# A change to a kernel

A Trainium2 kernel in Tile for eight cores. Each change is traced through the code before it is run; then its result is given, and at the end why.

## The inputs

From the reference program:

~~~python
D_MODEL = 1024
BATCH = 1
SEQ = 128
DEPTH = 1
DEC_BATCH = 1
DEC_SEQ = 256
PAST_LEN = 128
GRID_W = 64
N_HEADS = 8
HEAD_DIM = 64
V_DIM = 2 * HEAD_DIM
AXIS_DIM = HEAD_DIM // 2
ROPE_THETA = 10000.0
N_FOURIER_GROUPS = 4
FOURIER_GROUP = D_MODEL // N_FOURIER_GROUPS
D_FF = 2816
N_EXPERTS = 8
TOP_K = 2
Q_BLOCK = 128
EPS = 1e-6
SUBLN_EPS = 1e-5
N_MOD = 6
LAMBDA_INIT_0 = 0.8 - 0.6 * math.exp(-0.3 * 0)
kernel_name = "hybrid_diffattn_fnet_prefix_diffusion_step"
F32 = jnp.float32
_drawn_inputs = setup_float32
def setup_float32(seed: int = 0) -> dict:
    key = jax.random.key(0)
    ks = iter(jax.random.split(key, 40))
    nrm = lambda shape, s: jax.random.normal(next(ks), shape, F32) * s
    gain = lambda n: 1.0 + 0.02 * jax.random.normal(next(ks), (n,), F32)
    d = D_MODEL
    inv_d = d ** -0.5
    return {
        "x_prompt": nrm((BATCH, SEQ, d), 1.0),
        "x_sample": nrm((DEC_BATCH, DEC_SEQ, d), 1.0),
        "c": nrm((DEC_BATCH, d), 1.0),
        "cache_k_0": nrm((DEC_BATCH, PAST_LEN, N_HEADS, 2 * HEAD_DIM), 1.0),
        "cache_v_0": nrm((DEC_BATCH, PAST_LEN, N_HEADS, V_DIM), 1.0),
        "c_ctx": nrm((d,), 1.0),
        "ada_w_0": nrm((d, N_MOD * d), 0.5 * inv_d),
        "ada_b_0": nrm((N_MOD * d,), 0.02),
        "norm1_g_0": gain(d),
        "norm2_g_0": gain(d),
        "w_qkv_0": nrm((d, 3 * N_HEADS * 2 * HEAD_DIM), inv_d),
        "lambda_q1_0": nrm((HEAD_DIM,), 0.1),
        "lambda_k1_0": nrm((HEAD_DIM,), 0.1),
        "lambda_q2_0": nrm((HEAD_DIM,), 0.1),
        "lambda_k2_0": nrm((HEAD_DIM,), 0.1),
        "subln_g_0": gain(V_DIM),
        "w_o_0": nrm((N_HEADS * V_DIM, d), inv_d),
        "w_gu_0": nrm((d, 2 * D_FF), inv_d),
        "w_down_0": nrm((D_FF, d), D_FF ** -0.5),
        "ada_w_1": nrm((d, N_MOD * d), 0.5 * inv_d),
        "ada_b_1": nrm((N_MOD * d,), 0.02),
        "norm1_g_1": gain(d),
        "norm2_g_1": gain(d),
        "w_fourier_1": nrm((d, d), inv_d),
        "w_router_1": nrm((d, N_EXPERTS), inv_d),
        "w_gu_e_1": nrm((N_EXPERTS, d, 2 * D_FF), inv_d),
        "w_down_e_1": nrm((N_EXPERTS, D_FF, d), D_FF ** -0.5),
        "final_norm_g": gain(d),
    }
def setup_float32(seed=0):
    import zlib
    import numpy as np
    out = dict(_drawn_inputs(seed))
    spreads = {}
    factors = {'norm1_g_0': 3.117,
     'norm2_g_0': 5.082,
     'lambda_k1_0': 3.571,
     'lambda_q2_0': 3.299,
     'lambda_k2_0': 4.447,
     'subln_g_0': 8.0,
     'norm1_g_1': 52.994,
     'norm2_g_1': 8.987,
     'final_norm_g': 9.599,
     'cache_k_0': 8.0,
     'cache_v_0': 8.0}
    for name, (base, spread) in spreads.items():
        noise = np.random.default_rng([zlib.crc32(name.encode()), seed]).standard_normal(out[name].shape)
        drawn = base * np.exp(spread * noise) if base else spread * noise
        out[name] = __import__('jax').numpy.asarray(drawn.astype(out[name].dtype))
    for name, factor in factors.items():
        out[name] = (out[name] * factor).astype(out[name].dtype)
    return out
def setup_inputs():
    return {k: jnp.asarray(v).astype(jnp.bfloat16) for k, v in setup_float32(0).items()}
~~~

## The kernel

This version passes the check below. Parts that the changes do not touch are left out, as marked.

~~~python
import math
import numpy as np
import concourse.bass as bass
from concourse import mybir
BF = mybir.dt.bfloat16
F32 = mybir.dt.float32
F16 = mybir.dt.float16
U32 = mybir.dt.uint32
I32 = mybir.dt.int32
AF = mybir.ActivationFunctionType
ALU = mybir.AluOpType
AX = mybir.AxisListType
# ... lines 13 to 30 left out
def _tables():
    rows = 4
    row = np.repeat(np.arange(rows), 64).astype(np.float64)
    col = np.tile(np.arange(64), rows).astype(np.float64)
# ... lines 35 to 61 left out
def kernel(tc, ins, outs):
    nc = tc.nc
    V, S, G, T = nc.vector, nc.scalar, nc.gpsimd, nc.tensor
    h16_np, f32_np = _tables()
    h16_d = nc.inline_tensor(h16_np, name="tab16")
    f32_d = nc.inline_tensor(f32_np, name="tab32")
    pid = nc.partition_id()
    with tc.sbuf_pool(name="sb", bufs=1) as pool, tc.psum_pool(name="pp", bufs=8) as pp:
        PAR = {mybir.EngineType.PE, mybir.EngineType.Activation, mybir.EngineType.DVE}
# ... lines 71 to 77 stand in the diff
                "sel5": "Y2", "e0r": "Y8", "lgr": "Y8"}
        def sb(shape, dt, name):
            tag = TAGS.get(name, name)
            return pool.tile(shape, dt, name=name, tag=tag)
        def scr(name, dt=F32):
            return pool.tile([128, 384 if dt == F32 else 768], dt, name=name, tag="f384", bufs=7)
        def ps(name):
            return pp.tile([128, 512], F32, name=name, tag="ps")
        def ps16(name):
            return pp.tile([128, 1024], F16, name=name, tag="ps")
        def psb(name):
            return pp.tile([128, 1024], BF, name=name, tag="ps")
# ... lines 90 to 95 left out
        def warm(n, gate=None, cols=512):
            p = ps("warm")
            lhs = wz[:, 0:128] if gate is None else gate
            for _ in range(n):
                T.matmul(p[:, 0:cols], lhs, wz[:, 0:cols], start=True, stop=True)
# ... lines 101 to 109 left out
        ada_sb = sb([128, 12288], BF, "ada")
        ada0, ada1 = ada_sb[:, 0:6144], ada_sb[:, 6144:12288]
# ... lines 112 to 130 left out
        I32T, O32 = tf[:, 0:128], tf[:, 128:256]
# ... lines 132 to 134 left out
        rope = [pool.tile([128, 512], F32, name=f"rope{t}", tag="sgm", bufs=2) for t in range(2)]
# ... lines 136 to 145 left out
        def load_small(anchor):
            def go_(o, i):
                after(nc.gpsimd.dma_start(out=o, in_=i), anchor)
            for i, nm in enumerate(("lambda_q1_0", "lambda_k1_0", "lambda_q2_0", "lambda_k2_0")):
                go_(lamv[:, i, :], ins[nm][:].rearrange("(o f) -> o f", o=1).broadcast_to([128, 64]))
# ... lines 151 to 164 left out
        wgu = sb([128, 8, 704], BF, "wgu")
# ... lines 166 to 169 left out
        def load(o, i, anchor):
            after(nc.sync.dma_start(out=o, in_=i), anchor)
        def load_base(anchor):
            load(wo[:], ins["w_o_0"][:, :].rearrange("(k p) n -> p k n", p=128), anchor)
            for h in range(3):
                load(ada1[:, 2048 * h:2048 * h + 2048], ins["ada_w_1"][:, 2048 * h:2048 * h + 2048], anchor)
            load(th2[:], h16_d[:, 256:2310], anchor)
            for j in range(2):
                load(wf[:, j, :, :], wfr[:, j], anchor)
            for u in range(2):
                for h in range(2):
                    load(wgu[:, 4 * h:4 * h + 4, 352 * u:352 * u + 352], wgr[:, 4 * h:4 * h + 4, bass.ds(pid * 352 + 2816 * u, 352)], anchor)
            load(wd[:, 0:2, :], ins["w_down_0"][0:256, :].rearrange("(k p) n -> p k n", p=128), anchor)
            load(wd[0:96, 2, :], ins["w_down_0"][256:352, :], anchor)
# ... lines 184 to 190 left out
        def load_experts(n, anchor):
            for _ in range(n):
# ... lines 193 to 195 left out
                if isinstance(p, int):
                    if p in (0, 12, 18):
                        h = (0, 12, 18).index(p)
                        wedt.append(sb([128, (12, 6, 4)[h], 1024], BF, ("wedA", "wedB", "wedC")[h]))
                    base = 0 if p < 12 else 12 if p < 18 else 18
                    load(wedt[-1][:, p - base:p - base + 2], edr[:, p:p + 2], anchor)
                else:
                    g, u, k = p
                    lo, hi = 512 * g, min(512 * g + 512, 2816)
                    if g >= len(weg):
                        weg.append(sb([128, 8, 2, hi - lo], BF, f"weg{g}"))
                    load(weg[g][:, 4 * k:4 * k + 4, u, :], egr[:, 4 * k:4 * k + 4, 2816 * u + lo:2816 * u + hi], anchor)
        def exchange(moves):
            with tc.collective(replica_groups=GROUPS, shared_outs=[m[0] for m in moves], sems=len(moves)) as cc:
                for sem, (dst, src, kind, pat) in zip(cc.sems, moves):
                    inc = cc.remote_dma_broadcast_einops(dst, src, remote_sem=sem, **{kind: pat})
                    cc.wait_inc(sem, inc, acquire=[dst])
        def gather(dst, src):
            return (dst, src, "repeat", "R p f -> S p R f")
        def alltoall(dst, src):
            return (dst, src, "rearrange", "R p S f -> S p R f")
        def rsqrt(out, in_):
            n = in_.shape[1]
            G.tensor_tensor(out=out, in0=in_, in1=nhalf[:, 0:n], op=ALU.pow)
        ec = sb([128, 2], F32, "ec")
        S.activation(ec[:], cT[:], AF.Exp, scale=-1.0)
        V.tensor_scalar(out=ec[:], in0=ec[:], scalar1=1.0, scalar2=None, op0=ALU.add)
        V.reciprocal(ec[:], ec[:])
        sc32 = sb([128, 2], F32, "sc32")
        V.tensor_tensor(out=sc32[:], in0=ec[:], in1=cT[:], op=ALU.mult)
        s4 = sb([128, 2, 2], F16, "s4")
        V.tensor_copy(s4[:, :, 0], sc32[:])
        V.tensor_tensor(out=s4[:, :, 1], in0=sc32[:], in1=s4[:, :, 0], op=ALU.subtract)
        def ada(wt, cols, pt, base):
            for n, c0 in enumerate(cols):
                T.matmul(pt[:, base + 4 * n:base + 4 * n + 4], wt[:, c0:c0 + 128], s4[:].rearrange("p c h -> p (c h)"), start=True, stop=True)
        warm(12)
        pa = ps("pa")
        ada(ada0, [128 * i for i in range(16)], pa, 0)
        e0s = sb([128, 32], F32, "e0s")
        anchor_e0 = V.tensor_reduce(out=e0s[:], in_=pa[:, 0:64].rearrange("p (n h) -> p n h", h=2), op=ALU.add, axis=AX.X)
# ... lines 237 to 242 left out
        for h in range(4):
# ... lines 244 to 247 left out
            dst = xTb[:, 2 * h:2 * h + 2, :].rearrange("p j n -> p (j n)")
            if h % 2:
                S.copy(dst, px[:, 0:768])
            else:
                V.tensor_copy(dst, px[:, 0:768])
# ... lines 253 to 258 left out
        V.tensor_reduce(out=m0[:].rearrange("p a b c -> p (a b c)"), in_=e0r[:].rearrange("p r f -> p f r"), op=ALU.add, axis=AX.X)
        V.tensor_tensor(out=m0[:].rearrange("p a b c -> p (a b) c"), in0=m0[:].rearrange("p a b c -> p (a b) c"),
                        in1=bT1[:, 0:16].unsqueeze(2).broadcast_to([128, 16, 2]), op=ALU.add)
        a1 = sb([128, 8, 2], F32, "a1")
        V.scalar_tensor_tensor(out=a1[:], in0=m0[:, 1], scalar=1.0, in1=bT1[:, 48:56].unsqueeze(2).broadcast_to([128, 8, 2]), op0=ALU.add, op1=ALU.mult)
        sh4 = sb([128, 8, 2, 2], F16, "sh4")
        V.tensor_copy(sh4[:, :, :, 0], m0[:, 0])
        V.tensor_tensor(out=sh4[:, :, :, 1], in0=m0[:, 0], in1=sh4[:, :, :, 0], op=ALU.subtract)
        hh = sb([128, 8, 384], F16, "hh")
        hl = sb([128, 8, 384], F16, "hl")
        pq = [ps(f"pq{t}") for t in range(3)]
        psw0 = ps("psw0")
        wqf = wqkv[:].rearrange("p k t n -> p k (t n)")
        def qkv(j, t):
            T.matmul(pq[t][:, 0:384], hh[:, j, 128 * t:128 * t + 128], wqf[:, j, :], start=(j == 0), stop=False, skip_group_check=True)
            return T.matmul(pq[t][:, 0:256], hl[:, j, 128 * t:128 * t + 128], wqf[:, j, 0:256], start=False, stop=(j == 7), skip_group_check=True)
        anchor_qkv = None
        for j in range(8):
            for st, lo, hi in STREAMS:
                if j in (2, 6):
                    V.tensor_scalar(out=hh[:, j, lo:hi], in0=xTb[:, j, lo:hi], scalar1=a1[:, j, st:st + 1], scalar2=None, op0=ALU.mult)
                else:
# ... lines 281 to 287 stand in the diff
        load_base(anchor_qkv)
        sq = sb([128, 1024], F32, "sq")
        ss0 = sb([128, 3], F32, "ss0")
        r0 = sb([128, 3], F32, "r0")
        for t in range(3):
            S.activation(sq[:], xt[:, t, :], AF.Square, accum_out=ss0[:, t:t + 1])
        V.tensor_scalar(out=r0[:], in0=ss0[:], scalar1=1.0 / 1024, scalar2=1e-6, op0=ALU.mult, op1=ALU.add)
        rsqrt(r0[:], r0[:])
        xT = pool.tile([128, 384], F32, name="xT", tag="res", bufs=2)
        G.tensor_copy(xT[:], xTb[:, bass.ds(pid, 1), :].rearrange("p o n -> p (o n)"))
# ... lines 298 to 308 left out
        of = sb([128, 3], F32, "of")
# ... lines 310 to 314 left out
        e1r = sb([128, 8, 160], F32, "e1r")
        oT = pool.tile([128, 384], F16, name="oT", tag="s16", bufs=2)
# ... lines 317 to 319 left out
        W = (128, 384, 384)
        order = tc.manual_schedule(engines=PAR)
        order.__enter__()
        pv2 = psb("pv2")
        T.transpose(pv2[:, 0:96], vb[:], IB[0:96, 0:96])
        T.transpose(pv2[:, 128:169], vg[:], IB[0:41, 0:41])
        V.tensor_copy(bT[:], pv2[:, 0:96])
# ... lines 327 to 342 stand in the diff
        def evac_q(t):
            qr[t] = scr("qr")
            V.scalar_tensor_tensor(out=qr[t][:], in0=pq[t][:, 0:384], scalar=r0[:, t:t + 1], in1=sWb[:, min(t, 1), :], op0=ALU.mult, op1=ALU.add)
        def rope_rot(t):
            t1[t], t2 = scr("t1"), scr("t2")
            (G if t == 2 else V).tensor_tensor(out=t1[t][:, 0:256], in0=qr[t][:, 0:256], in1=rope[t - 1][:, 0:256], op=ALU.mult)
            pv4 = qr[t][:, 0:256].rearrange("p (b h f) -> p b h f", h=2, f=16)
# ... lines 350 to 353 left out
            V.tensor_tensor(out=t1[t][:, 0:256], in0=t1[t][:, 0:256], in1=t2[:, 0:256], op=ALU.add)
        pqT, pkT = ps("pqT"), ps("pkT")
        def tr(t, x):
            T.transpose(pqT[:, 128 * t:128 * t + 128], x[:, 0:128], I32T)
            T.transpose(pkT[:, 128 * t:128 * t + 128], x[:, 128:256], I32T)
        sps = {}
        def scores(t):
            for m in range(2):
                sps[t, m] = ps("s")[:, 0:W[t]]
# ... lines 363 to 365 left out
        def row_max(t):
            for m in range(2):
                V.tensor_reduce(out=mx[:, t, m:m + 1], in_=sps[t, m], op=ALU.max, axis=AX.X)
            V.tensor_scalar(out=mx[:, t, :], in0=mx[:, t, :], scalar1=-0.125, scalar2=None, op0=ALU.mult)
        ee, at, aT, po = {}, {}, {}, {}
        def exps(t):
            for m in range(2):
                ee[t, m] = scr("ee")
                S.activation(ee[t, m][:, 0:W[t]], sps[t, m], AF.Exp, bias=mx[:, t, m:m + 1], scale=0.125, accum_out=su[:, t, m:m + 1])
        def mix(t):
            V.reciprocal(c0[:, t, :], su[:, t, :])
            V.scalar_tensor_tensor(out=ra[:, t:t + 1], in0=su[:, t, 0:1], scalar=c0[:, t, 1:2], in1=nlam[:], op0=ALU.mult, op1=ALU.mult)
            at[t] = pool.tile([128, 384], F16, name="at", tag="at", bufs=2)
            V.scalar_tensor_tensor(out=at[t][:, 0:W[t]], in0=ee[t, 1][:, 0:W[t]], scalar=ra[:, t:t + 1], in1=ee[t, 0][:, 0:W[t]], op0=ALU.mult, op1=ALU.add)
        def at_transpose(t):
            pat = ps16("pat")
            for b in range(W[t] // 128):
                T.transpose(pat[:, 128 * b:128 * b + 128], at[t][:, 128 * b:128 * b + 128], I16)
            aT[t] = pool.tile([128, 384], F16, name="aT", tag="aT", bufs=2)
            S.copy(aT[t][:, 0:W[t]], pat[:, 0:W[t]])
        def av(t):
            po[t] = ps("po")
            vs = [v16[:, 0, :]] if t == 0 else [v16[:, 1, :], v16[:, 2, :], vc[:]]
            for b in range(len(vs)):
                T.matmul(po[t][:, 0:128], aT[t][:, 128 * b:128 * b + 128], vs[b], start=(b == 0), stop=(b == len(vs) - 1))
        def square(t):
            osq = scr("osq")
            S.activation(osq[:, 0:128], po[t][:, 0:128], AF.Square, scale=c0[:, t, 0:1], accum_out=orr[:, t:t + 1])
# ... lines 394 to 397 left out
        S.copy(qT[:, 0:128], pqT[:, 0:128])
        S.copy(kT[:, 0:128], pkT[:, 0:128])
        evac_q(1)
        rope_rot(1)
        pb2 = ps("pb2")
        ada(ada0, [128 * i for i in range(16, 32)], pb2, 0)
        scores(0)
        ada(ada0, [128 * i for i in range(32, 48)], pb2, 64)
        tr(1, t1[1])
        S.copy(kT[:, 384:512], pkc[:, 0:128])
        S.copy(v16[:, 0, :], qr[0][:, 256:384])
        S.copy(kv[:], qr[0][:, 128:384])
        S.copy(v16[:, 1, :], qr[1][:, 256:384])
        evac_q(2)
# ... lines 412 to 426 stand in the diff
        exps(0)
        row_max(1)
        exps(1)
        row_max(2)
# ... lines 431 to 448 stand in the diff
        warm(6, aT[2][:, 0:128])
        poT = ps16("poT")
        on = sb([128, 3, 128], F16, "on")
        for t in range(3):
            if t == 1:
                S.mul(on[:, t, :], po[t][:, 0:128], of[:, t:t + 1])
            else:
# ... lines 456 to 458 left out
        V.tensor_scalar(out=oT[:], in0=poT[:, 0:384], scalar1=gT[:, 40:41], scalar2=None, op0=ALU.mult)
        oR = sb([128, 8, 384], F16, "oR")
        exchange([gather(oR[:], oT[:])])
        sil = sb([128, 1], F32, "sil")
        S.activation(sil[:], on[:, 1, 0:1], AF.Silu)
        wcs = sb([128, 4, 2, 2, 128], F16, "wcs")
        for it in range(2):
            for k, tab in enumerate((C256, S256)):
                pw = ps("pw")
# ... lines 468 to 474 stand in the diff
            V.tensor_reduce(out=f, in_=e1r[:, :, r0_:r0_ + 16 * n].rearrange("p r f -> p f r"), op=ALU.add, axis=AX.X)
            f = md[:].rearrange("p a b c -> p (a b) c")
            V.tensor_tensor(out=f, in0=f, in1=bT[:, b0:b0 + 8 * n].unsqueeze(2).broadcast_to([128, 8 * n, 2]), op=ALU.add)
            mo = sb([128, n, 2], F32, name + "o")
            V.tensor_copy(mo[:], md[:, :, bass.ds(pid, 1), :].rearrange("p a o c -> p a (o c)"))
            return md, mo
        go = sb([128, 4], F32, "go")
# ... lines 482 to 484 left out
        sh16 = sb([128, 3, 8, 2], F16, "sh16")
        def scale_own(i, mo, n):
            V.tensor_scalar(out=ao[:, i, :], in0=mo[:, n, :], scalar1=1.0, scalar2=go[:, i:i + 1], op0=ALU.add, op1=ALU.mult)
        G1_0, G2_0 = mo0[:, 0], mo0[:, 3]
        scale_own(0, mo0, 2)
        V.tensor_copy(sh16[:, 0], md0[:, 1])
        def residual(name, psum, x, g):
            y = pool.tile([128, 384], F32, name=name, tag="res", bufs=2)
# ... lines 493 to 498 stand in the diff
        x2 = residual("x2", pwo, xT, G1_0)
        def send_norm(name, x, a, filler):
            xs = pool.tile([128, 384], F16, name=name + "s", tag="s16", bufs=2)
            for st, lo, hi in STREAMS:
                S.mul(xs[:, lo:hi], x[:, lo:hi], a[:, st:st + 1])
            xr = sb([128, 8, 384], F16, name + "r")
            x_sq = scr(name + "q")
            V.tensor_tensor(out=x_sq[:], in0=x[:], in1=x[:], op=ALU.mult)
            pss = ps(name + "p")
# ... lines 508 to 511 left out
            sr = sb([128, 8, 3], F32, name + "t")
            exchange([gather(xr[:], xs[:]), gather(sr[:], so[:])])
            filler(xs[:, 256:384])
            ssum = sb([128, 3], F32, name + "u")
            V.tensor_reduce(out=ssum[:], in_=sr[:].rearrange("p r t -> p t r"), op=ALU.add, axis=AX.X)
            V.tensor_scalar(out=ssum[:], in0=ssum[:], scalar1=1.0 / 1024, scalar2=1e-6, op0=ALU.mult, op1=ALU.add)
            r = sb([128, 3], F32, name + "v")
            rsqrt(r[:], ssum[:])
# ... lines 520 to 542 stand in the diff
        G1_1, G2_1 = mo1[:, 2], mo1[:, 5]
        hid = sb([128, 3, 384], F16, "hid")
        rb2 = None
        anchor_ffn = None
        for f, (f0, f1) in enumerate(FF):
            w = f1 - f0
            pg = []
            for u in range(2):
                p = ps("pgu")
                for k in range(8):
                    m = T.matmul(p[0:w, 0:384], wgu[:, k, 352 * u + f0:352 * u + f1], xr2[:, k, :], start=(k == 0), stop=(k == 7))
# ... lines 554 to 559 stand in the diff
                    rb2 = sb([128, 384], F32, "rb2")
                    S.copy(rb2[:], pb[:, 0:384])
            tg, tu, sg = scr("tg"), scr("tu"), scr("sg")
            V.tensor_tensor(out=tg[0:w, :], in0=pg[0][0:w, 0:384], in1=rb2[0:w, :], op=ALU.mult)
            V.tensor_tensor(out=tu[0:w, :], in0=pg[1][0:w, 0:384], in1=rb2[0:w, :], op=ALU.mult)
            for st, lo, hi in STREAMS:
                S.activation(sg[0:w, lo:hi], tg[0:w, lo:hi], AF.Silu, bias=sw[0:w, 2 * f, st:st + 1])
                V.scalar_tensor_tensor(out=hid[0:w, f, lo:hi], in0=tu[0:w, lo:hi], scalar=sw[0:w, 2 * f + 1, st:st + 1], in1=sg[0:w, lo:hi], op0=ALU.add, op1=ALU.mult)
        load_experts(6, anchor_ffn)
        kv2 = sb([128, 256], BF, "kv2")
        after(G.tensor_copy(kv2[:], kv[:]), anchor_ffn)
        kvr = sb([128, 8, 256], BF, "kvr")
        exchange([gather(kvr[:], kv2[:])])
        dn = sb([128, 8, 384], F16, "dn")
# ... lines 574 to 577 left out
        def evac(c):
            down(c, 2)
            if c % 2:
                S.copy(dn[:, c, :], pd[c][:, 0:384])
            else:
                V.tensor_copy(dn[:, c, :], pd[c][:, 0:384])
        for c in range(5):
            pd[c] = ps("pdn")
# ... lines 586 to 589 left out
        for c in range(5, 8):
            pd[c] = ps("pdn")
# ... lines 592 to 595 left out
        exchange([alltoall(dr[:], dn[:])])
        rows = sb([128, 7, 128], F32, "rows")
        vecs = (G1_1[:, 0:1], G1_1[:, 1:2], ao[:, 2, 0:1], ao[:, 2, 1:2], G2_1[:, 0:1], G2_1[:, 1:2], go[:, 3:4])
        for lo, hi in ((0, 4), (4, 7)):
            pr = ps("pr")
            for i in range(lo, hi):
                T.matmul(pr[:, 128 * (i - lo):128 * (i - lo) + 128], vecs[i].broadcast_to([128, 128]), I32T, start=True, stop=True, skip_group_check=True)
            S.copy(rows[:, lo:hi].rearrange("p n f -> p (n f)"), pr[:, 0:128 * (hi - lo)])
        ga = sb([128, 2, 128], F32, "ga")
        V.tensor_tensor(out=ga[:], in0=rows[:, 0:2], in1=rows[:, 2:4], op=ALU.mult)
        shg = sb([128, 2], F32, "shg")
        psh = ps("psh")
        for k in range(8):
            T.matmul(psh[:, 0:2], wcs[:, k // 2, k % 2, 0, :], sh16[:, 1, k, :], start=(k == 0), stop=(k == 7))
        V.tensor_tensor(out=shg[:], in0=psh[:, 0:2], in1=G1_1, op=ALU.mult)
        wr32 = sb([128, 8, 8], F32, "wr32")
        V.tensor_copy(wr32[:], wr[:])
        wra = sb([128, 2, 8], F32, "wra")
        for st in range(2):
            V.tensor_scalar(out=wra[:, st, :], in0=wro[:], scalar1=ao[:, 2, st:st + 1], scalar2=None, op0=ALU.mult)
        pz = ps("pz")
        for k in range(8):
            T.matmul(pz[0:2, 0:8], md1[:, 3, k, :], wr32[:, k, :], start=(k == 0), stop=(k == 7))
        zs = sb([2, 8], F32, "zs")
        V.tensor_copy(zs[:], pz[0:2, 0:8])
# ... lines 621 to 627 stand in the diff
            m = T.matmul(pds[:, 0:384], I16, dr[:, j, :], start=(j == 0), stop=(j == 7))
            anchor_e4 = anchor_e4 or m
        x3 = residual("x3", pds, x2, G2_0)
        load_experts(1, anchor_e4)
        x3f = scr("x3f")
# ... lines 633 to 639 stand in the diff
            if 1 in parts:
                V.tensor_tensor(out=out[:, 128:384].rearrange("p (t f) -> p t f", t=2), in0=a[:, 128:384].rearrange("p (t f) -> p t f", t=2),
                                in1=i[:, 1].unsqueeze(1).broadcast_to([128, 2, 128]), op=ALU.mult)
        def fill_fourier(gate):
            S.copy(x3f[:], x3[:])
            for st, lo, L in ((0, 0, 128), (1, 128, 256)):
                V.scalar_tensor_tensor(out=x3f[:, lo:lo + 1], in0=shg[:, st:st + 1], scalar=math.sqrt(L / 256.0), in1=x3[:, lo:lo + 1], op0=ALU.mult, op1=ALU.add)
            warm(4, gate)
            ptm = ps("ptm")
            for t in range(3):
# ... lines 650 to 656 stand in the diff
        V.tensor_scalar(out=r3s[:, 1:3], in0=r3[:, 1:3], scalar1=1.0 / 256, scalar2=None, op0=ALU.mult)
        ab = sb([128, 3, 256], F16, "ab")
        anchor_mix = None
        def feat(t):
            nonlocal anchor_mix
            p = ps("pab")
            for k in range(8):
                m = T.matmul(p[:, 0:256], xr3[:, k, 128 * t:128 * t + 128], wcs[:, k // 2, k % 2].rearrange("p c n -> p (c n)"), start=(k == 0), stop=(k == 7))
# ... lines 665 to 667 left out
            else:
                S.mul(ab[:, t, :], p[:, 0:256], r3s[:, t:t + 1])
        pmx, pmy, pmt, plg = ps("pmx"), ps("pmy"), ps("pmt"), ps("plg")
        x4 = pool.tile([128, 384], F32, name="x4", tag="res", bufs=2)
        x4q, xkt = scr("x4q"), scr("xkt")
        def logits(t):
            T.matmul(plg[:, 9 * t:9 * t + 8], x4[:, 128 * t:128 * t + 128], wra[:, min(t, 1), :], start=True, stop=True, skip_group_check=True)
            T.matmul(plg[:, 9 * t + 8:9 * t + 9], x4q[:, 128 * t:128 * t + 128], O32[:, 0:1], start=True, stop=True, skip_group_check=True)
# ... lines 676 to 680 left out
        T.matmul(pmt[:, 0:128], C128, ab[:, 0, 0:128], start=True, stop=False, skip_group_check=True)
        T.matmul(pmt[:, 0:128], NS128, ab[:, 0, 128:256], start=False, stop=True, skip_group_check=True)
        feat(2)
        V.scalar_tensor_tensor(out=x4[:, 0:128], in0=pmx[:, 0:128], scalar=G1_1[:, 0:1], in1=x3f[:, 0:128], op0=ALU.mult, op1=ALU.add)
# ... lines 685 to 688 left out
        for o in range(2):
            for i, (t, k) in enumerate(KT):
                T.matmul(pmt[:, 128 + 128 * o:256 + 128 * o], (NS256 if k else C256)[:, t - 1, 128 * o:128 * o + 128], ab[:, t, 128 * k:128 * k + 128], start=(i == 0), stop=(i == 3), skip_group_check=True)
        logits(0)
        V.scalar_tensor_tensor(out=x4[:, 128:384], in0=pmy[:, 0:256], scalar=G1_1[:, 1:2], in1=x3f[:, 128:384], op0=ALU.mult, op1=ALU.add)
# ... lines 694 to 698 left out
        S.copy(lgo[:], plg[:, 0:27])
        xk = pool.tile([128, 384], F16, name="xk", tag="s16", bufs=2)
        V.tensor_tensor(out=xk[:], in0=xkt[:], in1=x3ta[:, 0:384], op=ALU.add)
        xkr = sb([128, 8, 384], F16, "xkr")
        lgr = sb([128, 8, 27], F32, "lgr")
        exchange([gather(lgr[:], lgo[:]), gather(xkr[:], xk[:])])
        pz2 = ps("pz2")
        T.matmul(pz2[:, 0:24], O32[0:2, :], zd[:].rearrange("p s e -> p (s e)"), start=True, stop=True)
        S.copy(swr[:].rearrange("p s e -> p (s e)"), pz2[:, 0:24])
# ... lines 708 to 714 stand in the diff
        warm(8, xk[:, 256:384])
        load_experts(99, anchor_x4)
        nc.sync.dma_start(out=outs[2][0], in_=kvr[:, :, 0:128])
        nc.sync.dma_start(out=outs[3][0], in_=kvr[:, :, 128:256])
        lg0 = sb([128, 3, 9], F32, "lg0")
        V.tensor_reduce(out=lg0[:].rearrange("p t e -> p (t e)"), in_=lgr[:].rearrange("p r f -> p f r"), op=ALU.add, axis=AX.X)
        r4 = sb([128, 3], F32, "r4")
        V.tensor_scalar(out=r4[:], in0=lg0[:, :, 8], scalar1=1.0 / 1024, scalar2=1e-6, op0=ALU.mult, op1=ALU.add)
        rsqrt(r4[:], r4[:])
        warm(7, xkr[:, 7, 0:128])
# ... lines 725 to 727 left out
        V.tensor_tensor(out=lg[:], in0=lg0[:, :, 0:8], in1=r4[:].unsqueeze(2).broadcast_to([128, 3, 8]), op=ALU.mult)
        V.tensor_tensor(out=lg[:], in0=lg[:], in1=swr[:], op=ALU.add)
# ... lines 730 to 737 left out
        V.tensor_tensor(out=k0[:], in0=IOTA8, in1=tif[:, :, 0:1].broadcast_to([128, 3, 8]), op=ALU.is_equal)
        V.tensor_tensor(out=k1[:], in0=IOTA8, in1=tif[:, :, 1:2].broadcast_to([128, 3, 8]), op=ALU.is_equal)
        mk = sb([128, 3, 8], F16, "mk")
        V.tensor_tensor(out=mk[:], in0=k0[:], in1=k1[:], op=ALU.add)
        ppos = ps("ppos")
        mkf = mk[:].rearrange("p t e -> p (t e)")
        T.matmul(ppos[:, 0:24], U16, mkf, start=True, stop=False, skip_group_check=True)
        T.matmul(ppos[:, 8:24], O16, mkf[:, 0:16], start=False, stop=False, skip_group_check=True)
        T.matmul(ppos[:, 16:24], O16, mkf[:, 0:8], start=False, stop=True, skip_group_check=True)
        pnt = ps("pnt")
        for t in range(3):
            T.matmul(pnt[:, 0:8], O16, mkf[:, 8 * t:8 * t + 8], start=(t == 0), stop=(t == 2))
        warm(3, xkr[:, 7, 0:128])
        pos = sb([128, 3, 8], F32, "pos")
        V.scalar_tensor_tensor(out=pos[:].rearrange("p t e -> p (t e)"), in0=ppos[:, 0:24], scalar=1.0, in1=mkf, op0=ALU.add, op1=ALU.mult)
        V.tensor_scalar(out=pos[:], in0=pos[:], scalar1=-1.0, scalar2=None, op0=ALU.add)
        poso = sb([128, 3], F32, "poso")
        V.tensor_copy(poso[:], pos[:, :, bass.ds(pid, 1)].rearrange("p t o -> p (t o)"))
        def gate_weights():
            zz = sb([128, 3], F32, "zz")
            V.tensor_tensor(out=zz[:], in0=top[:, :, 1], in1=top[:, :, 0], op=ALU.subtract)
            G.tensor_tensor(out=zz[:], in0=etab[:, 0:3], in1=zz[:], op=ALU.pow)
            gt = sb([128, 2, 3], F32, "gt")
            V.tensor_scalar(out=gt[:, 0, :], in0=zz[:], scalar1=1.0, scalar2=None, op0=ALU.add)
            V.reciprocal(gt[:, 0, :], gt[:, 0, :])
            V.tensor_tensor(out=gt[:, 1, :], in0=zz[:], in1=gt[:, 0, :], op=ALU.mult)
            gates = sb([128, 3, 8], F32, "gates")
            V.tensor_tensor(out=gates[:], in0=k0[:], in1=gt[:, 0, :].unsqueeze(2).broadcast_to([128, 3, 8]), op=ALU.mult)
            gk = sb([128, 3, 8], F32, "gk")
# ... lines 767 to 779 stand in the diff
                V.tensor_scalar(out=po_[:], in0=poso[:], scalar1=-128.0 * b, scalar2=None, op0=ALU.add)
                V.tensor_scalar(out=pa_[:], in0=pos[:], scalar1=-128.0 * b, scalar2=None, op0=ALU.add)
            selr = pool.tile([128, 3, 128], F16, name="selr", tag="aT", bufs=2)
            sel1 = pool.tile([128, 3, 128], F16, name="sel1", tag="aT", bufs=2)
            for t in range(3):
                V.tensor_scalar(out=selr[:, t, :], in0=IOTA, scalar1=po_[:, t:t + 1], scalar2=r4[:, t:t + 1], op0=ALU.is_equal, op1=ALU.mult)
            for t in range(3):
                V.tensor_scalar(out=sel1[:, t, :], in0=IOTA, scalar1=po_[:, t:t + 1], scalar2=None, op0=ALU.is_equal)
# ... lines 788 to 795 stand in the diff
                for k in range(4):
                    j = 4 * q + k
                    o = phg[q][:, 128 * k:128 * k + 128]
                    for t in range(3):
                        T.matmul(o, xkr[:, j, 128 * t:128 * t + 128], selr[:, t, :], start=(t == 0), stop=False, skip_group_check=True)
# ... lines 801 to 817 stand in the diff
                tiles = list(range(4 * g, min(4 * g + 4, 22)))
                pgt = ps("pgt")
                put = ps("put")
                for u, p in ((0, pgt), (1, put)):
                    blocks = [(0, 8)]
                    if g == 0 and u == 0:
                        blocks = [(0, 8)]
                    for k0_, k1_ in blocks:
                        for n, f in enumerate(tiles):
                            for k in range(k0_, k1_):
                                T.matmul(p[:, 128 * n:128 * n + 128], weg[g][:, k, u, 128 * n:128 * n + 128], hg[:, k, :], start=(k == 0), stop=(k == 7), skip_group_check=True)
                wn = 128 * len(tiles)
                sgm = pool.tile([128, 512], F32, name="sgm", tag="sgm", bufs=2)
# ... lines 831 to 837 stand in the diff
            py = [ps("py0"), ps("py1")]
# ... lines 839 to 851 stand in the diff
                if e % 2:
                    V.tensor_copy(cw[:, e, :], p[:, 0:384])
                else:
                    S.copy(cw[:, e, :], p[:, 0:384])
            pc = ps("pc")
            for t in range(3):
                for e in range(8):
# ... lines 859 to 887 stand in the diff
        r5 = sb([128, 3], F32, "r5")
        V.tensor_reduce(out=r5[:], in_=fsr[:].rearrange("p r t -> p t r"), op=ALU.add, axis=AX.X)
        V.tensor_scalar(out=r5[:], in0=r5[:], scalar1=1.0 / 1024, scalar2=1e-6, op0=ALU.mult, op1=ALU.add)
        rsqrt(r5[:], r5[:])
# ... lines 892 to 900 stand in the diff
~~~

## The check

Each version is built for the chip and then run in the instruction-level simulator with its race detector on. The run must end, and the outputs must be finite and agree with the reference within bounds. A version can fail by a data race, a semaphore race, a deadlock, NaN or inf, wrong values, a read of memory that it has not written, or a refusal by the build. The simulator fills memory that was never written with NaN and refuses most reads of bytes that still belong to an earlier tile. Tile gives a tile its slot at its first write; tiles of one tag take their slots in the order in which the code first writes them, while other ready work may be reordered; a deadlock over slots is found when the kernel is built.

## Change 1, to the kernel above

~~~diff
--- before.py
+++ after.py
@@ -71,7 +71,7 @@
         TAGS = {"ada": "W1", "wedA": "W1", "xTb": "W2", "wedB": "W2", "wqkv": "W3", "kvr": "W3", "wedC": "W3",
                 "xt": "X1", "oR": "X1", "dr": "X1", "xkr": "X1", "yb": "X1",
                 "hh": "X2", "n2r": "X2", "n3r": "X2", "hd": "X2",
-                "hl": "X3", "e1r": "X3", "dn": "X3", "cw": "X3", "fr": "X3",
+                "hl": "X3", "e1r": "X3", "dn": "X3", "cw": "X3", "fr": "X2",
                 "wgu": "G4", "weg4": "G4", "wd": "G5", "weg5": "G5", "sq": "weg0", "lamv": "weg1", "lp": "weg2",
                 "sWb": "Y2", "wcs": "Y2", "qT": "Y3", "rb2": "Y3", "ab": "Y3", "selt": "Y6", "yr": "Y6", "wf": "Y6", "sw0": "weg3",
                 "wo": "Y7", "hg": "Y7", "kT": "Y4", "hid": "Y4", "yo": "Y4",
@@ -281,7 +281,6 @@
                     S.mul(hh[:, j, lo:hi], xTb[:, j, lo:hi], a1[:, j, st:st + 1])
             for st, lo, hi in STREAMS:
                 V.scalar_tensor_tensor(out=hl[:, j, lo:hi], in0=xTb[:, j, lo:hi], scalar=a1[:, j, st:st + 1], in1=hh[:, j, lo:hi], op0=ALU.mult, op1=ALU.subtract)
-            T.matmul(psw0[0:4, 0:384], sh4[:, j].rearrange("p c h -> p (c h)"), wqf[:, j, :], start=(j == 0), stop=(j == 7), skip_group_check=True)
             for t in (0, 1):
                 last = qkv(j, t)
             anchor_qkv = anchor_qkv or last
@@ -327,16 +326,18 @@
         V.tensor_copy(gT[:], pv2[:, 128:169])
         V.tensor_tensor(out=lp[:], in0=lamv[:, 0:4:2, :], in1=lamv[:, 1:4:2, :], op=ALU.mult)
         V.tensor_reduce(out=ls[:], in_=lp[:], op=ALU.add, axis=AX.X)
+        for j in range(8):
+            T.matmul(psw0[0:4, 0:384], sh4[:, j].rearrange("p c h -> p (c h)"), wqf[:, j, :], start=(j == 0), stop=(j == 7), skip_group_check=True)
         S.copy(sw0[:, 0, :], psw0[0:4, 0:384])
         V.tensor_tensor(out=sw0[:, 1, :], in0=psw0[0:4, 0:384], in1=sw0[:, 0, :], op=ALU.subtract)
-        for j in range(4):
+        for j in range(5):
             qkv(j, 2)
         swb = [ps(f"swb{c}") for c in range(2)]
         for c in range(2):
             for h in range(2):
                 T.matmul(swb[c][:, 0:384], SEL[:, c, :], sw0[:, h, :], start=(h == 0), stop=(h == 1))
             S.copy(sWb[:, c, :], swb[c][:, 0:384])
-        for j in range(4, 8):
+        for j in range(5, 8):
             qkv(j, 2)
         qr = [None] * 3
         t1 = [None] * 3
@@ -412,15 +413,16 @@
         rope_rot(2)
         S.copy(v16[:, 2, :], qr[2][:, 256:384])
         S.activation(le[:], ls[:], AF.Exp)
-        ada(ada1, [128 * i for i in range(24)], pb2, 128)
+        ada(ada1, [128 * i for i in range(12)], pb2, 128)
+        warm(4)
         tr(2, t1[2])
         V.tensor_copy(qT[:, 128:384], pqT[:, 128:384])
         S.copy(kT[:, 128:384], pkT[:, 128:384])
-        ada(ada1, [128 * i for i in range(24, 36)], pb2, 224)
+        ada(ada1, [128 * i for i in range(12, 24)], pb2, 176)
         scores(1)
         anchor_sc = scores(2)
         load_experts(2, anchor_sc)
-        ada(ada1, [128 * i for i in range(36, 48)], pb2, 272)
+        ada(ada1, [128 * i for i in range(24, 48)], pb2, 224)
         row_max(0)
         V.tensor_tensor(out=nlam[:], in0=le[:, 1:2], in1=le[:, 0:1], op=ALU.subtract)
         V.tensor_scalar(out=nlam[:], in0=nlam[:], scalar1=-0.2, scalar2=None, op0=ALU.add)
@@ -431,18 +433,18 @@
         exps(2)
         mix(1)
         at_transpose(1)
+        av(1)
+        square(1)
+        mix(2)
+        at_transpose(2)
         mix(0)
-        at_transpose(0)
-        av(1)
         V.tensor_reduce(out=e1s[:], in_=pb2[:, 0:320].rearrange("p (n h) -> p n h", h=2), op=ALU.add, axis=AX.X)
         exchange([gather(e1r[:], e1s[:])])
-        square(1)
-        mix(2)
+        av(2)
+        square(2)
+        at_transpose(0)
         av(0)
         square(0)
-        at_transpose(2)
-        av(2)
-        square(2)
         V.tensor_scalar(out=orr[:], in0=orr[:], scalar1=1.0 / 128, scalar2=1e-5, op0=ALU.mult, op1=ALU.add)
         rsqrt(orr[:], orr[:])
         V.scalar_tensor_tensor(out=of[:], in0=orr[:], scalar=0.8, in1=c0[:, :, 0], op0=ALU.mult, op1=ALU.mult)
@@ -468,7 +470,10 @@
                 for jt in range(2):
                     T.matmul(pw[:], tab[:, jt, 128 * it:128 * it + 128], wf[:, jt].rearrange("p g n -> p (g n)"), start=(jt == 0), stop=(jt == 1))
                 S.copy(wcs[:, :, it, k, :], pw[:].rearrange("p (g n) -> p g n", g=4))
-        warm(4, oT[:, 256:384])
+        psw = [ps("psw0"), ps("psw1")]
+        def ffn_shift(u):
+            for k in range(8):
+                T.matmul(psw[u][0:2, 0:352], sh16[:, 0, k, :], wgu[:, k, 352 * u:352 * u + 352], start=(k == 0), stop=(k == 7))
         def mods(name, r0_, n, b0):
             md = sb([128, n, 8, 2], F32, name)
             f = md[:].rearrange("p a b c -> p (a b c)")
@@ -493,6 +498,7 @@
             for st, lo, hi in STREAMS:
                 V.scalar_tensor_tensor(out=y[:, lo:hi], in0=psum[:, lo:hi], scalar=g[:, st:st + 1], in1=x[:, lo:hi], op0=ALU.mult, op1=ALU.add)
             return y
+        ffn_shift(0)
         pwo = ps("pwo")
         for j in range(8):
             T.matmul(pwo[:, 0:384], wo[:, j, :], oR[:, j, :], start=(j == 0), stop=(j == 7))
@@ -520,23 +526,24 @@
             return xr, r
         sw = sb([128, 6, 2], F32, "sw")
         md1 = mo1 = None
+        swt = []
         def fill_ffn(gate):
             nonlocal md1, mo1
-            psw = [ps("psw0"), ps("psw1")]
-            pst = ps("pst")
-            for u in range(2):
-                for k in range(8):
-                    T.matmul(psw[u][0:2, 0:352], sh16[:, 0, k, :], wgu[:, k, 352 * u:352 * u + 352], start=(k == 0), stop=(k == 7))
+            ffn_shift(1)
+            warm(4, gate)
             md1, mo1 = mods("md1", 64, 6, 48)
             scale_own(1, mo1, 1)
             scale_own(2, mo1, 4)
             V.tensor_copy(sh16[:, 1], md1[:, 0])
             V.tensor_copy(sh16[:, 2], md1[:, 3])
             for u in range(2):
-                swt = scr("swt")
-                S.copy(swt[0:2, 0:352], psw[u][0:2, 0:352])
+                swt.append(scr("swt"))
+                S.copy(swt[u][0:2, 0:352], psw[u][0:2, 0:352])
+        def ffn_shift_columns():
+            pst = ps("pst")
+            for u in range(2):
                 for f, (f0, f1) in enumerate(FF):
-                    T.transpose(pst[0:f1 - f0, 4 * f + 2 * u:4 * f + 2 * u + 2], swt[0:2, f0:f1], I32T[0:2, 0:2])
+                    T.transpose(pst[0:f1 - f0, 4 * f + 2 * u:4 * f + 2 * u + 2], swt[u][0:2, f0:f1], I32T[0:2, 0:2])
             for f, (f0, f1) in enumerate(FF):
                 S.copy(sw[0:f1 - f0, 2 * f:2 * f + 2, :].rearrange("p a b -> p (a b)"), pst[0:f1 - f0, 4 * f:4 * f + 4])
         xr2, r2 = send_norm("n2", x2, ao[:, 0], fill_ffn)
@@ -554,6 +561,7 @@
                     anchor_ffn = anchor_ffn or m
                 pg.append(p)
                 if f == 0 and u == 0:
+                    ffn_shift_columns()
                     pb = ps("rb2p")
                     for t in range(3):
                         T.matmul(pb[:, 128 * t:128 * t + 128], r2[:, t:t + 1].broadcast_to([128, 128]), I32T, start=True, stop=True, skip_group_check=True)
@@ -621,7 +629,7 @@
         zd = sb([2, 3, 8], F32, "zd")
         for t in range(3):
             V.tensor_scalar(out=zd[:, t, :], in0=zs[:], scalar1=I32T[0:2, min(t, 1):min(t, 1) + 1], scalar2=None, op0=ALU.mult)
-        warm(5)
+        warm(3)
         pds = ps("pds")
         anchor_e4 = None
         for j in range(8):
@@ -633,7 +641,10 @@
         x3tm = pool.tile([128, 512], F32, name="x3tm", tag="sgm", bufs=2)
         x3ta = pool.tile([128, 512], F32, name="x3ta", tag="sgm", bufs=2)
         swr = sb([128, 3, 8], F32, "swr")
-        srow = sb([2, 8, 128], F16, "srow")
+        srow = sb([128, 8, 128], F16, "srow")
+        ind = sb([128, 128], F16, "ind")
+        G.memset(srow[:], 0.0)
+        G.memset(ind[:], 0.0)
         def rowmul(out, a, i, parts=(0, 1)):
             if 0 in parts:
                 V.tensor_tensor(out=out[:, 0:128], in0=a[:, 0:128], in1=i[:, 0], op=ALU.mult)
@@ -650,7 +661,7 @@
                 T.transpose(ptm[:, 128 * t:128 * t + 128], x3f[:, 128 * t:128 * t + 128], I32T)
             S.copy(x3tm[:, 0:384], ptm[:, 0:384])
             rowmul(x3ta, x3tm, rows[:, 2:4])
-            warm(4)
+            warm(2)
         xr3, r3 = send_norm("n3", x3, ao[:, 1], fill_fourier)
         r3s = sb([128, 3], F32, "r3s")
         V.tensor_scalar(out=r3s[:, 0:1], in0=r3[:, 0:1], scalar1=1.0 / math.sqrt(128 * 256), scalar2=None, op0=ALU.mult)
@@ -708,7 +719,7 @@
         psr = ps16("psr")
         for k in range(8):
             T.transpose(psr[0:2, 128 * k:128 * k + 128], sh16[:, 2, k, :], I16)
-        S.copy(srow[:].rearrange("p k f -> p (k f)"), psr[0:2, 0:1024])
+        S.copy(srow[0:2].rearrange("p k f -> p (k f)"), psr[0:2, 0:1024])
         x4t = pool.tile([128, 384], F32, name="x4t", tag="res", bufs=2)
         rowmul(x4t, pmt, rows[:, 0:2])
         anchor_x4 = V.tensor_tensor(out=x4t[:], in0=x4t[:], in1=x3tm[:, 0:384], op=ALU.add)
@@ -767,13 +778,11 @@
             V.tensor_tensor(out=gk[:], in0=k1[:], in1=gt[:, 1, :].unsqueeze(2).broadcast_to([128, 3, 8]), op=ALU.mult)
             V.tensor_tensor(out=gates[:], in0=gates[:], in1=gk[:], op=ALU.add)
             return gates
-        gates = None
+        gates = n_most = None
         nmax = sb([128, 1], F32, "nmax")
         nmaxi = sb([128, 1], I32, "nmaxi")
-        V.tensor_reduce(out=nmax[:], in_=pnt[:, 0:8], op=ALU.max, axis=AX.X)
-        V.tensor_copy(nmaxi[:], nmax[:])
         def expert(b):
-            nonlocal gates
+            nonlocal gates, n_most
             po_, pa_ = poso, pos
             if b:
                 po_, pa_ = sb([128, 3], F32, "posb"), sb([128, 3, 8], F32, "posc")
@@ -788,8 +797,7 @@
             pin = ps("pin")
             for t in range(3):
                 T.matmul(pin[0:2, 0:128], TSTR[:, t, :], sel1[:, t, :], start=(t == 0), stop=(t == 2))
-            ind = sb([2, 128], F16, "ind")
-            V.tensor_copy(ind[:], pin[0:2, 0:128])
+            V.tensor_copy(ind[0:2, :], pin[0:2, 0:128])
             hg = sb([128, 8, 128], F16, "hg")
             phg = [ps("phg0"), ps("phg1")]
             for q in range(2):
@@ -801,17 +809,20 @@
                     T.matmul(o, srow[:, j, :], ind[:], start=False, stop=True, skip_group_check=True)
                 dst = hg[:, 4 * q:4 * q + 4, :].rearrange("p k s -> p (k s)")
                 if q:
-                    V.tensor_copy(dst, phg[q][:])
+                    V.tensor_copy(dst[:, 0:256], phg[q][:, 0:256])
+                    S.copy(dst[:, 256:512], phg[q][:, 256:512])
                 else:
                     S.copy(dst, phg[q][:])
             if gates is None:
                 gates = gate_weights()
+                V.tensor_reduce(out=nmax[:], in_=pnt[:, 0:8], op=ALU.max, axis=AX.X)
+                V.tensor_copy(nmaxi[:], nmax[:])
             hd = sb([128, 22, 128], F16, "hd")
             cw = sb([128, 8, 384], F16, "cw")
             sel5 = sb([128, 5, 3, 128], F16, "sel5")
             sels = []
             def combine_select(e):
-                sels.append(sel5[:, e] if e < 5 else pool.tile([128, 3, 128], F16, name="selg", tag="at", bufs=2))
+                sels.append(sel5[:, e] if e < 5 else pool.tile([128, 3, 128], F16, name="selg", tag="at" if e < 7 else "s16", bufs=2))
                 for t in range(3):
                     V.tensor_scalar(out=sels[e][:, t, :], in0=IOTA, scalar1=pa_[:, t, e:e + 1], scalar2=gates[:, t, e:e + 1], op0=ALU.is_equal, op1=ALU.mult)
             for g in range(6):
@@ -831,7 +842,6 @@
                 S.activation(sgm[:, 0:wn], pgt[:, 0:wn], AF.Silu)
                 if 1 <= g < 5:
                     combine_select(len(sels))
-                if 1 <= g < 4:
                     combine_select(len(sels))
                 V.tensor_tensor(out=hd[:, tiles[0]:tiles[-1] + 1, :].rearrange("p f s -> p (f s)"), in0=put[:, 0:wn], in1=sgm[:, 0:wn], op=ALU.mult)
             yo = sb([128, 8, 128], F16, "yo")
@@ -839,13 +849,13 @@
             for f in range(22):
                 for q in range(2):
                     T.matmul(py[q][:], hd[:, f, :], wed(f)[:, 512 * q:512 * q + 512], start=(f == 0), stop=(f == 21))
+                if f == 3 and b == 0:
+                    n_most = nc.values_load(nmaxi[0:1, 0:1], min_val=0, max_val=384)
             S.copy(yo[:, 0:4, :].rearrange("p k s -> p (k s)"), py[0][:])
             V.tensor_copy(yo[:, 4:8, :].rearrange("p k s -> p (k s)"), py[1][:])
             yr = sb([128, 8, 128], F16, "yr")
             exchange([alltoall(yr[:], yo[:])])
             for e in range(8):
-                if e == 7:
-                    combine_select(7)
                 p = ps16("pcw")
                 for t in range(3):
                     T.transpose(p[:, 128 * t:128 * t + 128], sels[e][:, t, :], I16)
@@ -859,29 +869,30 @@
                     T.matmul(pc[:, 128 * t:128 * t + 128], cw[:, e, 128 * t:128 * t + 128], yr[:, e, :], start=(e == 0), stop=(e == 7), skip_group_check=True)
             return pc
         pc = expert(0)
-        x5, x5q = pool.tile([128, 384], F32, name="x5", tag="res", bufs=2), scr("x5q")
-        fso = sb([128, 3], F32, "fso")
-        fo = pool.tile([128, 384], F16, name="fo", tag="s16", bufs=2)
-        for t in range(3):
-            c = slice(128 * t, 128 * t + 128)
-            V.tensor_tensor(out=x5[:, c], in0=pc[:, c], in1=rows[:, 4 + min(t, 1)], op=ALU.mult)
-            V.tensor_tensor(out=x5[:, c], in0=x5[:, c], in1=x4t[:, c], op=ALU.add)
         order.__exit__(None, None, None)
-        load = nc.values_load(nmaxi[0:1, 0:1], min_val=0, max_val=384)
-        with tc.If(load > 128):
+        with tc.If(n_most > 128):
             for b in (1, 2):
                 pcb = expert(b)
                 xb = scr("xb")
                 for t in range(3):
                     c = slice(128 * t, 128 * t + 128)
                     V.tensor_tensor(out=xb[:, c], in0=pcb[:, c], in1=rows[:, 4 + min(t, 1)], op=ALU.mult)
-                    V.tensor_tensor(out=x5[:, c], in0=x5[:, c], in1=xb[:, c], op=ALU.add)
+                    V.tensor_tensor(out=x4t[:, c], in0=x4t[:, c], in1=xb[:, c], op=ALU.add)
         order = tc.manual_schedule(engines=PAR)
         order.__enter__()
+        x5, x5q = scr("x5"), scr("x5q")
+        fso = sb([128, 3], F32, "fso")
+        fo = pool.tile([128, 384], F16, name="fo", tag="s16", bufs=2)
+        c = slice(0, 256)
+        V.tensor_tensor(out=x5[:, c].rearrange("p (t f) -> p t f", t=2), in0=pc[:, c].rearrange("p (t f) -> p t f", t=2), in1=rows[:, 4:6], op=ALU.mult)
+        V.tensor_tensor(out=x5[:, c], in0=x5[:, c], in1=x4t[:, c], op=ALU.add)
+        c = slice(256, 384)
+        V.tensor_tensor(out=x5[:, c], in0=pc[:, c], in1=rows[:, 5], op=ALU.mult)
+        V.tensor_tensor(out=x5[:, c], in0=x5[:, c], in1=x4t[:, c], op=ALU.add)
         for t in range(3):
             c = slice(128 * t, 128 * t + 128)
             S.activation(x5q[:, c], x5[:, c], AF.Square, accum_out=fso[:, t:t + 1])
-            V.tensor_tensor(out=fo[:, c], in0=x5[:, c], in1=rows[:, 6], op=ALU.mult)
+        V.tensor_tensor(out=fo[:].rearrange("p (t f) -> p t f", t=3), in0=x5[:].rearrange("p (t f) -> p t f", t=3), in1=rows[:, 6:7].broadcast_to([128, 3, 128]), op=ALU.mult)
         fr = sb([128, 8, 3, 128], F16, "fr")
         fsr = sb([128, 8, 3], F32, "fsr")
         exchange([gather(fsr[:], fso[:]), gather(fr[:].rearrange("p r t f -> p r (t f)"), fo[:])])
@@ -892,9 +903,8 @@
         yb = sb([128, 3, 8, 128], BF, "yb")
         for t in range(3):
             dst = outs[0][0] if t == 0 else outs[1][0, 128 * (t - 1):128 * t]
-            h = 8 if t < 2 else 5
+            h = 5
             V.tensor_scalar(out=yb[:, t, 0:h], in0=fr[:, 0:h, t, :], scalar1=r5[:, t:t + 1], scalar2=None, op0=ALU.mult)
-            if h < 8:
-                S.mul(yb[:, t, h:8], fr[:, h:8, t, :], r5[:, t:t + 1])
-            (nc.scalar if t == 1 else nc.sync).dma_start(out=dst, in_=yb[:, t].rearrange("p r f -> p (r f)"))
+            S.mul(yb[:, t, h:8], fr[:, h:8, t, :], r5[:, t:t + 1])
+            nc.sync.dma_start(out=dst, in_=yb[:, t].rearrange("p r f -> p (r f)"))
         order.__exit__(None, None, None)
~~~

### Trace

**Step 1, inventory.**
- TAGS: `fr` moves from X3 to X2.
- The `psw0` matmuls leave the QKV loop and run after `pv2`. The t=2 QKV loop splits at 5 instead of 4.
- `ada(ada1, ...)` is re-cut as 12/12/24 with `warm(4)` added; the columns of `pb2` are affected.
- Attention order becomes 1, 2, 0 (tags `at`, `aT`, `f384`, `ps`).
- `ffn_shift` is split over two calls. `swt` becomes a list, and `ffn_shift_columns` runs inside the FFN loop.
- `srow` and `ind` grow to 128 partitions with `G.memset`. `ind` leaves `expert`.
- Warm counts change.
- The `nmax` reduction moves into `expert(0)`, and `values_load` to f == 3.
- `phg[1]` is evacuated by two engines.
- `combine_select` runs two per g for g = 1..4. Select 7 uses tag `s16`.
- `x5` moves behind the If into `f384`. `pc` lives across the If, and the If adds into `x4t`.
- Output: the split at 5 applies to all t, and every DMA goes on sync.

**Step 2, X2 and X3.** Does `fr` fit and arrive after the last reader? `hh` is 8·384·2 = 6144 bytes, `hd` 22·128·2 = 5632, `fr` 8·3·128·2 = 6144, so the slot does not grow. Its preceding X2 tile is `hd`, last read by `T.matmul(py[q][:], hd[:, f, :], ...)`, which precedes the exchange feeding `pc`, and `fo` needs `pc`. The transfer names `fr` in `shared_outs`, and its slot comes free through the release of the X2 tile before it.

**Step 3, `psw0`.** Is anything read before the eight matmuls? `sh4` and `wqf` are complete by then. The loop runs j = 0 (start) to j = 7 (stop), and `S.copy(sw0[:, 0, :], psw0[0:4, 0:384])` follows. `pq[2]` gets j = 0..4, then 5..7: all eight, once each. The SEL matmuls between write `swb`, another bank, so no `first_mm` clears the open group; the Trainium skill's PSUM page limits clearing to the bank written.

**Step 4, `pb2` columns.** Four columns per block. `ada0` fills 0..63 and 64..127. `ada1` blocks 0..11 fill 128..175, 12..23 fill 176..223, 24..47 fill 224..319. The reduction reads `pb2[:, 0:320]`, exactly covered.

The added `warm(4)` takes one bank. Visible live tiles there are `pqT`, `pkT`, `pb2`, two score tiles, and possibly `pq[2]` and `pkc`: seven. The last two are freed by ACT and DVE work needing no later PE instruction. Then `pqT` and `pkT` leave, and scores 1 and 2 make seven with `pb2`.

**Step 5, attention order.** Do two slots suffice for `at` and `aT`? First writes are 1, 2, 0. `at[0]` needs `at[1]` back: `at_transpose(1)` stands before `mix(0)`. `aT[0]` needs `aT[1]` back: `av(1)` precedes `at_transpose(0)` on PE. `warm(6, aT[2][:, 0:128])` still reads a held slot, since `aT[0]` takes the other one.

Scratch: six `ee` tiles plus the first `osq` make seven, and `mix(1)` has already freed two. `square(t)` reads `c0[:, t, 0:1]`, written by `mix(t)`, which comes first for 1, 2 and 0. All three columns of `orr` are written before its `tensor_scalar`.

**Step 6, FFN shift.** Who writes `sh16[:, 0]` before `ffn_shift(0)`? `V.tensor_copy(sh16[:, 0], md0[:, 1])`, earlier in code. `psw[1]` takes its bank only at its first write inside `fill_ffn`, so declaring it early holds nothing. The copies to `swt[0]` and `swt[1]` come after both groups. `ffn_shift_columns` reads those before `tg`, `tu` and `sg` are made; scratch then holds at most a handful. `sw` is written there at f = 0, u = 0, before the first Silu takes it as bias. Transposes fill columns 4f+2u..+1 for f = 0..2, u = 0..1, and the copies take 4f..4f+3: complete. The function's `u` and `f` are local, so the outer loops are not disturbed.

**Step 7, `srow` and `ind`.** The contraction now spans 128 partitions. Could rows 2..127 hold NaN? `G.memset(srow[:], 0.0)` and `G.memset(ind[:], 0.0)` cover them; only `srow[0:2]` and `ind[0:2, :]` are rewritten, also in later experts, so the rest stays zero. Both are SBUF, legal for GpSimd. Overlapping writes inside one tile give Tile a tracked dependency. Free bytes per partition are 2048 and 256 as before.

**Step 8, `phg[1]` by two engines.** The skill's PSUM page says DVE and ACT reading one bank and quadrant together collide. Both reads name the same tile `phg[q]`, and Tile serializes any same-bank pair of two engines within a tensor. The halves 0:256 and 256:512 cover `dst`.

**Step 9, `nmax` and the load.** `pnt` stays live past `phg`: `pnt`, `pin`, `phg0`, `phg1` and a warm bank, five of eight. `nmaxi` is written on DVE before the g loop. The load at f == 3 waits on that write only, and the write needs no PE instruction after it, so no cycle forms. `nonlocal gates, n_most` carries the value to `tc.If(n_most > 128)`. The b == 0 test keeps it out of the If. How `values_load` behaves inside a manual order is not printed; no line shows a refusal.

**Step 10, selects.** Trips g = 1, 2, 3, 4 give 0-1, 2-3, 4-5, 6-7: eight, with e == 7's late call removed. Selects 5 and 6 use the two `at` slots. Select 7 takes an `s16` slot, 768 bytes like its fellows. Visible order there is `oT`, `n2s`, `n3s`, `xk`, `selg`, so it needs `n3s`, whose gather and warm readers are long done. `fo` comes later, after the transposes.

**Step 11, `pc` over the If.** `pc` holds one bank, leaving seven. Inside, `pin`, two `phg`, `pgt`/`put`, two `py`, `pcw` and `pcb` appear in sequence and free progressively, so seven suffice. Values: `x4t` gains b = 1, 2 terms if taken; afterwards `x5 = pc·rows + x4t`, the same sum. Columns 0:256 use `rows[:, 4:6]`, columns 256:384 row 5, matching `4 + min(t, 1)`. Only `pc` is in PSUM, so the one-PSUM-input rule holds. `rows[:, 6:7]` is [128,1,128], broadcast to three. `x5` and `x5q` take scratch slots after `xb`.

**Step 12, output.** Ranks 0..4 go by DVE and 5..7 by ACT for each t, all eight written before the DMA on sync.

**Step 13, weighing.** No fault was found. The riskiest new accesses are `pc` read after the If, closed by its own held bank, and the widened `srow`/`ind` contraction, closed by the two memsets. Residual doubt rests on `values_load` within the manual order. The forecast is a pass.

Verdict before the run: it passes the check (chance of passing: 82 in 100).

### Result

The version deadlocked.

~~~text
concourse.bass_interp.DeadlockException: Deadlock detected!
Tile pin_1847 (needed by I-1834, BassTileConditionalBlock from kernel.py::873) is waiting for a slot of tag 'ps' of pool 'pp' (bufs=8); only 1 of that tag's slots is held (by pc_1808), but this control-flow block can't start until as many are free as its body uses.
If the tiles on a line above must be live at the same time, raise bufs= for their tag or give some of them another tag.
Core 0, ins I-3027, InstTensorTensor from kernel.py::887 deadlocked waiting for instruction I-3015, InstTensorTensor from kernel.py::879 to start in instruction I-3027
Core 0, ins I-3028, InstTensorTensor from kernel.py::888 deadlocked waiting for instruction I-3016, InstTensorTensor from kernel.py::880 to complete in instruction I-3028
Core 0, ins I-3028, InstTensorTensor from kernel.py::888 deadlocked waiting for instruction I-3018, InstTensorTensor from kernel.py::880 to complete in instruction I-3028
Core 0, ins I-3028, InstTensorTensor from kernel.py::888 deadlocked waiting for instruction I-3027, InstTensorTensor from kernel.py::887 to complete in instruction I-3028
Core 0, ins I-3028, InstTensorTensor from kernel.py::888 deadlocked waiting for instruction I-3015, InstTensorTensor from kernel.py::879 to start in instruction I-3028
Core 0, ins I-3029, InstTensorTensor from kernel.py::890 deadlocked waiting for instruction I-3028, InstTensorTensor from kernel.py::888 to start in instruction I-3029
Core 0, ins I-3029, InstTensorTensor from kernel.py::890 deadlocked waiting for instruction I-3015, InstTensorTensor from kernel.py::879 to start in instruction I-3029
Core 0, ins I-3029, InstTensorTensor from kernel.py::890 deadlocked waiting for instruction I-3027, InstTensorTensor from kernel.py::887 to start in instruction I-3029
Core 0, ins I-3030, InstTensorTensor from kernel.py::891 deadlocked waiting for instruction I-3029, InstTensorTensor from kernel.py::890 to complete in instruction I-3030
[cut]
~~~

## Trying a fix

The uncut part of the message says that the block at line 873, `with tc.If(n_most > 128):`, cannot start: `pin_1847` waits for a slot of tag `ps`, and `pc_1808` holds one of the 8. The block needs its slots free at entry. Its body runs `expert` twice, with `pin`, two `phg`, six `pgt`/`put` pairs, two `py`, eight `pcw` and one `pc` each time, so it cycles through all eight. The change set this off by moving the multiplications by `rows` that read `pc` behind the If: `pc` leaves only after the block, and the block starts only after `pc` leaves. A repair can take `pc` out of PSUM first. Doing the multiplication before the If needs no extra copy, and the additions into `x4t` stay as changed.

~~~diff
--- before.py
+++ after.py
@@ -870,4 +870,7 @@
             return pc
         pc = expert(0)
+        x5 = pool.tile([128, 384], F32, name="x5", tag="res", bufs=2)
+        V.tensor_tensor(out=x5[:, 0:256].rearrange("p (t f) -> p t f", t=2), in0=pc[:, 0:256].rearrange("p (t f) -> p t f", t=2), in1=rows[:, 4:6], op=ALU.mult)
+        V.tensor_tensor(out=x5[:, 256:384], in0=pc[:, 256:384], in1=rows[:, 5], op=ALU.mult)
         order.__exit__(None, None, None)
         with tc.If(n_most > 128):
@@ -881,13 +884,8 @@
         order = tc.manual_schedule(engines=PAR)
         order.__enter__()
-        x5, x5q = scr("x5"), scr("x5q")
+        x5q = scr("x5q")
         fso = sb([128, 3], F32, "fso")
         fo = pool.tile([128, 384], F16, name="fo", tag="s16", bufs=2)
-        c = slice(0, 256)
-        V.tensor_tensor(out=x5[:, c].rearrange("p (t f) -> p t f", t=2), in0=pc[:, c].rearrange("p (t f) -> p t f", t=2), in1=rows[:, 4:6], op=ALU.mult)
-        V.tensor_tensor(out=x5[:, c], in0=x5[:, c], in1=x4t[:, c], op=ALU.add)
-        c = slice(256, 384)
-        V.tensor_tensor(out=x5[:, c], in0=pc[:, c], in1=rows[:, 5], op=ALU.mult)
-        V.tensor_tensor(out=x5[:, c], in0=x5[:, c], in1=x4t[:, c], op=ALU.add)
+        V.tensor_tensor(out=x5[:], in0=x5[:], in1=x4t[:], op=ALU.add)
         for t in range(3):
             c = slice(128 * t, 128 * t + 128)
~~~

`pc` now has its last reader before the If, so all eight `ps` slots can be free at entry. `x5` takes the `res` slot of `x4` and stays there beside `x4t`; the body writes no new `res` tile, so two slots suffice. The body's `s16`, `at`, `aT`, `sgm` and `f384` tiles find no holder that outlives the block. The sum is unchanged. What remains is a fault hidden so far, above all around the early `values_load`; a pass is likely. Chance of passing: 85 in 100.

The patched version passed the check.

The run confirms that the block can start once the multiplications read `pc` before it. The patch cures the fault for the check; the patched version was not run on a chip. It gives up part of the change: those multiplications stand before the If again, and `x5` takes a `res` slot instead of an `f384` one. The additions of `x4t` stay behind the If. A copy of `pc` to SBUF before the block was another place to mend.

## Why change 1 failed

The deciding rule is Tile's, and the message states it: a control-flow block is scheduled as one unit and starts only when as many slots of a tag are free as its body uses. Here seven free slots were not enough, although the tiles of the body free progressively. The kernel before the change was protected because it computed `x5` from `pc` before the If, so `pc` was released in time.

On a chip. The build stops while the instructions are being ordered, so no program exists and nothing reaches a chip.

The trace in hindsight. Step 11 went wrong: "`pc` holds one bank, leaving seven. Inside, ... appear in sequence and free progressively, so seven suffice." It saw the held slot, then treated the body as straight-line code that could run in seven. It did not ask what the block needs in order to start. Setting `bufs=8` beside the eight slots that the body uses and the one that `pc` holds across it would have shown that the block cannot start.

Step 13 repeated the error by closing the risk with "its own held bank", which is exactly what stops the block. Its remaining doubt, `values_load` in the manual order, was misplaced: the patched version leaves that load at `f == 3` and passes.

Step 2 names `hd` as the X2 tile before `fr`, but does not mention that the If body makes further `hd` tiles in between. That does not cause this failure, and the patched version has the same placement of `fr`.

To carry over. When a change moves the last read of a pool tile from before a `tc.If` to after it, count the slots of that tag that the body uses and add those held across the block by tiles that the body does not use: if the sum exceeds `bufs`, the block cannot start.
